# RWKV-7 triangular inverse rebuilt around direct diagonal-block DMAs and predicated merges, plus explicit activation-table preloads

A Trainium2 kernel in Tile, reviewed for correctness before it was run.

## The reference

~~~python
import math
import jax, jax.numpy as jnp
from jax import lax
import numpy as np
D_MODEL = 1024
BATCH = 1
SEQ = 512
DEPTH = 2
DEC_BATCH = 8
DEC_SEQ = 8
PAST_LEN = 4096
PAGE_SIZE = 128
N_BRANCH = 4
CHUNK = 64
NORM_EPS = 1e-6
MIN_FORGET = 1e-30
HG_H = 4
HG_DK = 64
HG_DV = 64
HG_W = HG_H * HG_DV
GLA_H = 4
GLA_DK = 32
GLA_DV = 64
GLA_RANK = 16
GLA_TAU = 16.0
GLA_W = GLA_H * GLA_DV
RW_H = 4
RW_N = 64
RW_W = RW_H * RW_N
RW_DECAY_RANK = 64
RW_A_RANK = 64
RW_G_RANK = 128
RW_COLS = 3 * RW_W + RW_DECAY_RANK + RW_A_RANK + RW_G_RANK
RW_LN_EPS = 64e-5
RET_H = 4
RET_DK = 64
RET_DV = 64
RET_W = RET_H * RET_DV
ROPE_BASE = 10000.0
BRANCH_W = HG_W
D_FF = 256 * (-(-(8 * D_MODEL) // (3 * 256)))
IN_WIDTHS = (HG_H * HG_DK, HG_H * HG_DK, HG_W, HG_W,
             GLA_H * GLA_DK, GLA_H * GLA_DK, GLA_W, GLA_RANK, GLA_W,
             RW_COLS,
             RET_H * RET_DK, RET_H * RET_DK, RET_W, RET_W,
             N_BRANCH * D_MODEL)
N_IN = sum(IN_WIDTHS)
RW_WIDTHS = (RW_W, RW_DECAY_RANK, RW_W, RW_W, RW_A_RANK, RW_G_RANK)
kernel_name = 'hybrid_hgrn2_gla_rwkv7_retnet_step'
def _split(t, widths):
    return jnp.split(t, [int(i) for i in np.cumsum(widths)[:-1]], axis=-1)
def _heads(t, n):
    return t.reshape(t.shape[:-1] + (n, t.shape[-1] // n))
def _rmsnorm(x, w):
    xf = x.astype(jnp.float32)
    y = xf * lax.rsqrt(jnp.mean(xf * xf, axis=-1, keepdims=True) + NORM_EPS)
    return (y * w.astype(jnp.float32)).astype(x.dtype)
def _head_rms(o):
    return o * lax.rsqrt(jnp.mean(o * o, axis=-1, keepdims=True) + NORM_EPS)
def _head_layernorm(o, w, b):
    mu = jnp.mean(o, axis=-1, keepdims=True)
    var = jnp.mean(jnp.square(o - mu), axis=-1, keepdims=True)
    return (o - mu) * lax.rsqrt(var + RW_LN_EPS) * w.reshape(o.shape[-2:]) + b.reshape(o.shape[-2:])
def _rotary(x, pos):
    half = x.shape[-1] // 2
    inv = ROPE_BASE ** (-jnp.arange(half, dtype=jnp.float32) / half)
    ang = pos[:, None] * inv[None, :]
    cos = jnp.cos(ang)[None, :, None, :]
    sin = jnp.sin(ang)[None, :, None, :]
    x1, x2 = x[..., :half], x[..., half:]
    return jnp.concatenate([x1 * cos - x2 * sin, x1 * sin + x2 * cos], axis=-1)
def gated_linear_attention_chunked(q, k, v, log_g, s0):
    B, L, H, _ = q.shape
    dv = v.shape[-1]
    C = math.gcd(L, CHUNK)
    n = L // C
    def to_chunks(t):
        return t.reshape(B, n, C, H, t.shape[-1]).transpose(1, 0, 3, 2, 4)
    causal = jnp.tril(jnp.ones((C, C), dtype=jnp.float32))[None, None, :, :, None]
    def step(S, inp):
        qb, kb, vb, gb = inp
        b = jnp.cumsum(gb, axis=2)
        diff = b[:, :, :, None, :] - b[:, :, None, :, :]
        decay = jnp.exp(jnp.where(causal > 0, diff, 0.0)) * causal
        scores = jnp.sum(qb[:, :, :, None, :] * kb[:, :, None, :, :] * decay, axis=-1)
        o = (jnp.einsum('bhts,bhsv->bhtv', scores, vb)
             + jnp.einsum('bhtk,bhkv->bhtv', qb * jnp.exp(b), S))
        b_last = b[:, :, -1:, :]
        S_new = (jnp.exp(b_last[:, :, 0, :])[..., None] * S
                 + jnp.einsum('bhsk,bhsv->bhkv', kb * jnp.exp(b_last - b), vb))
        return S_new, o
    S, o = lax.scan(step, s0.astype(jnp.float32),
                    (to_chunks(q), to_chunks(k), to_chunks(v), to_chunks(log_g)))
    o = o.transpose(1, 0, 3, 2, 4).reshape(B, L, H, dv)
    return o, S
def rwkv7_recurrence(r, log_w, k, v, kk, a, s0):
    def step(S, inp):
        r_t, lw_t, k_t, v_t, kk_t, a_t = inp
        kS = jnp.einsum('bhk,bhkv->bhv', kk_t, S)
        S = (jnp.exp(lw_t)[..., None] * S
             - (a_t * kk_t)[..., None] * kS[..., None, :]
             + k_t[..., None] * v_t[..., None, :])
        return S, jnp.einsum('bhk,bhkv->bhv', r_t, S)
    xs = (r.transpose(1, 0, 2, 3), log_w.transpose(1, 0, 2, 3), k.transpose(1, 0, 2, 3),
          v.transpose(1, 0, 2, 3), kk.transpose(1, 0, 2, 3), a.transpose(1, 0, 2, 3))
    S, o = lax.scan(step, s0.astype(jnp.float32), xs)
    return o.transpose(1, 0, 2, 3), S
def token_mixing(h, pos, states, lw):
    f32 = jnp.float32
    B, L, _ = h.shape
    s_hg, s_gla, s_rw, s_shift, s_ret = states
    proj = (h @ lw['w_in']).astype(f32)
    (hg_q, hg_f, hg_i, hg_g, gla_q, gla_k, gla_v, gla_a, gla_g, rw_cols,
     ret_q, ret_k, ret_v, ret_g, gate_logits) = _split(proj, IN_WIDTHS)
    lb = lw['hg_lb']
    forget = lb + (1.0 - lb) * jax.nn.sigmoid(hg_f)
    log_f = jnp.log(jnp.maximum(forget, MIN_FORGET))
    o_hg, n_hg = gated_linear_attention_chunked(
        _heads(jax.nn.silu(hg_q), HG_H), _heads(1.0 - forget, HG_H),
        _heads(hg_i, HG_H), _heads(log_f, HG_H), s_hg)
    o_hg = (_head_rms(o_hg) * lw['hg_norm_w']).reshape(B, L, HG_W) * jax.nn.silu(hg_g)
    log_a = jax.nn.log_sigmoid(gla_a @ lw['gla_wa2'] + lw['gla_ba']) / GLA_TAU
    o_gla, n_gla = gated_linear_attention_chunked(
        _heads(gla_q * GLA_DK ** -0.5, GLA_H), _heads(gla_k, GLA_H),
        _heads(gla_v, GLA_H), _heads(log_a, GLA_H), s_gla)
    o_gla = (_head_rms(o_gla) * lw['gla_norm_w']).reshape(B, L, GLA_W) * jax.nn.silu(gla_g)
    prev = jnp.concatenate([s_shift.astype(f32)[:, None, :], rw_cols[:, :-1]], axis=1)
    rw_mix = rw_cols + (prev - rw_cols) * lw['rw_mu']
    r, w_d, k, v, a_d, g_d = _split(rw_mix, RW_WIDTHS)
    log_w = -math.exp(-0.5) * jax.nn.sigmoid(lw['rw_w0'] + jnp.tanh(w_d) @ lw['rw_w2'])
    a = jax.nn.sigmoid(lw['rw_a0'] + a_d @ lw['rw_a2'])
    g = jax.nn.sigmoid(g_d) @ lw['rw_g2']
    kk = _heads(k * lw['rw_kk'], RW_H)
    kk = kk / jnp.maximum(jnp.sqrt(jnp.sum(kk * kk, axis=-1, keepdims=True)), 1e-12)
    k = k * (1.0 + (a - 1.0) * lw['rw_ka'])
    r_h, k_h, v_h = _heads(r, RW_H), _heads(k, RW_H), _heads(v, RW_H)
    o_rw, n_rw = rwkv7_recurrence(r_h, _heads(log_w, RW_H), k_h, v_h, kk, _heads(a, RW_H), s_rw)
    bonus = jnp.sum(r_h * k_h * lw['rw_rk'].reshape(RW_H, RW_N), axis=-1, keepdims=True) * v_h
    o_rw = (_head_layernorm(o_rw, lw['rw_ln_w'], lw['rw_ln_b']) + bonus).reshape(B, L, RW_W) * g
    q_r = _rotary(_heads(ret_q, RET_H), pos)
    k_r = _rotary(_heads(ret_k, RET_H), pos) * RET_DK ** -0.5
    log_gamma = jnp.log1p(-jnp.exp2(-5.0 - jnp.arange(RET_H, dtype=f32)))
    log_gamma = jnp.broadcast_to(log_gamma[:, None], (B, L, RET_H, 1))
    o_ret, n_ret = gated_linear_attention_chunked(q_r, k_r, _heads(ret_v, RET_H), log_gamma, s_ret)
    o_ret = _head_rms(o_ret).reshape(B, L, RET_W) * jax.nn.silu(ret_g)
    branches = jnp.stack([o_hg, o_gla, o_rw, o_ret], axis=2).astype(h.dtype)
    up = jnp.einsum('blnc,ncd->blnd', branches, lw['w_branch'])
    gates = jax.nn.sigmoid(gate_logits.reshape(B, L, N_BRANCH, D_MODEL))
    merged = jnp.sum(gates * up, axis=2).astype(h.dtype)
    y = merged @ lw['w_out']
    dt = h.dtype
    new_states = (n_hg.astype(dt), n_gla.astype(dt), n_rw.astype(dt),
                  rw_cols[:, -1].astype(dt), n_ret.astype(dt))
    return y, new_states
def decoder_layer(x, pos, states, lw):
    y, new_states = token_mixing(_rmsnorm(x, lw['attn_norm']), pos, states, lw)
    x = x + y.astype(x.dtype)
    h = _rmsnorm(x, lw['ffn_norm'])
    g, u = jnp.split(h @ lw['w_ffn_in'], 2, axis=-1)
    x = x + ((jax.nn.silu(g) * u) @ lw['w_ffn_out']).astype(x.dtype)
    return x, new_states
def setup_inputs(seed: int = 0) -> dict:
    key = jax.random.key(seed)
    keys = iter(jax.random.split(key, 40))
    def nrm(shape, scale):
        return scale * jax.random.normal(next(keys), shape, jnp.float32)
    return {
        'x_prompt': nrm((BATCH, SEQ, D_MODEL), 1.0),
        'x_sample': nrm((DEC_BATCH, DEC_SEQ, D_MODEL), 1.0),
        'state_hgrn': nrm((DEPTH, DEC_BATCH, HG_H, HG_DK, HG_DV), 0.5),
        'state_gla': nrm((DEPTH, DEC_BATCH, GLA_H, GLA_DK, GLA_DV), 0.5),
        'state_rwkv': nrm((DEPTH, DEC_BATCH, RW_H, RW_N, RW_N), 0.5),
        'state_rwkv_shift': nrm((DEPTH, DEC_BATCH, RW_COLS), 1.0),
        'state_ret': nrm((DEPTH, DEC_BATCH, RET_H, RET_DK, RET_DV), 0.5),
        'attn_norm_w': 1.0 + nrm((DEPTH, D_MODEL), 0.1),
        'w_in': nrm((DEPTH, D_MODEL, N_IN), D_MODEL ** -0.5),
        'hg_lb_logits': nrm((DEPTH, HG_H * HG_DK), 0.5),
        'hg_norm_w': 1.0 + nrm((DEPTH, HG_DV), 0.1),
        'gla_wa2': nrm((DEPTH, GLA_RANK, GLA_H * GLA_DK), GLA_RANK ** -0.5),
        'gla_ba': nrm((DEPTH, GLA_H * GLA_DK), 0.1),
        'gla_norm_w': 1.0 + nrm((DEPTH, GLA_DV), 0.1),
        'rw_mu': jax.random.uniform(next(keys), (DEPTH, RW_COLS), jnp.float32),
        'rw_w0': nrm((DEPTH, RW_W), 0.5),
        'rw_w2': nrm((DEPTH, RW_DECAY_RANK, RW_W), 0.1 * RW_DECAY_RANK ** -0.5),
        'rw_a0': nrm((DEPTH, RW_W), 0.1),
        'rw_a2': nrm((DEPTH, RW_A_RANK, RW_W), 0.1 * RW_A_RANK ** -0.5),
        'rw_g2': nrm((DEPTH, RW_G_RANK, RW_W), RW_G_RANK ** -0.5),
        'rw_kk': 0.85 + nrm((DEPTH, RW_W), 0.1),
        'rw_ka': 1.0 + nrm((DEPTH, RW_W), 0.1),
        'rw_rk': nrm((DEPTH, RW_W), 0.1),
        'rw_ln_w': 1.0 + nrm((DEPTH, RW_W), 0.1),
        'rw_ln_b': nrm((DEPTH, RW_W), 0.01),
        'w_branch': nrm((DEPTH, N_BRANCH, BRANCH_W, D_MODEL), BRANCH_W ** -0.5),
        'w_out': nrm((DEPTH, D_MODEL, D_MODEL), D_MODEL ** -0.5),
        'ffn_norm_w': 1.0 + nrm((DEPTH, D_MODEL), 0.1),
        'w_ffn_in': nrm((DEPTH, D_MODEL, 2 * D_FF), D_MODEL ** -0.5),
        'w_ffn_out': nrm((DEPTH, D_FF, D_MODEL), D_FF ** -0.5),
        'final_norm_w': 1.0 + nrm((D_MODEL,), 0.1),
    }
def reference(x_prompt, x_sample, state_hgrn, state_gla, state_rwkv, state_rwkv_shift, state_ret,
              attn_norm_w, w_in, hg_lb_logits, hg_norm_w, gla_wa2, gla_ba, gla_norm_w,
              rw_mu, rw_w0, rw_w2, rw_a0, rw_a2, rw_g2, rw_kk, rw_ka, rw_rk, rw_ln_w, rw_ln_b,
              w_branch, w_out, ffn_norm_w, w_ffn_in, w_ffn_out, final_norm_w):
    f32 = jnp.float32
    lb_p = jax.nn.softmax(hg_lb_logits.astype(f32), axis=0)
    lower_bounds = jnp.cumsum(lb_p, axis=0) - lb_p[0:1]
    Bp, Lp, _ = x_prompt.shape
    Ls = x_sample.shape[1]
    pos_p = jnp.arange(Lp, dtype=f32)
    pos_s = float(PAST_LEN) + jnp.arange(Ls, dtype=f32)
    dt = x_prompt.dtype
    zero_states = (jnp.zeros((Bp, HG_H, HG_DK, HG_DV), dt),
                   jnp.zeros((Bp, GLA_H, GLA_DK, GLA_DV), dt),
                   jnp.zeros((Bp, RW_H, RW_N, RW_N), dt),
                   jnp.zeros((Bp, RW_COLS), dt),
                   jnp.zeros((Bp, RET_H, RET_DK, RET_DV), dt))
    xp, xs = x_prompt, x_sample
    p_states, s_states = [], []
    for l in range(DEPTH):
        lw = {
            'attn_norm': attn_norm_w[l], 'w_in': w_in[l],
            'hg_lb': lower_bounds[l], 'hg_norm_w': hg_norm_w[l],
            'gla_wa2': gla_wa2[l], 'gla_ba': gla_ba[l], 'gla_norm_w': gla_norm_w[l],
            'rw_mu': rw_mu[l], 'rw_w0': rw_w0[l], 'rw_w2': rw_w2[l], 'rw_a0': rw_a0[l],
            'rw_a2': rw_a2[l], 'rw_g2': rw_g2[l], 'rw_kk': rw_kk[l], 'rw_ka': rw_ka[l],
            'rw_rk': rw_rk[l], 'rw_ln_w': rw_ln_w[l], 'rw_ln_b': rw_ln_b[l],
            'w_branch': w_branch[l], 'w_out': w_out[l],
            'ffn_norm': ffn_norm_w[l], 'w_ffn_in': w_ffn_in[l], 'w_ffn_out': w_ffn_out[l],
        }
        xp, sp = decoder_layer(xp, pos_p, zero_states, lw)
        xs, ss = decoder_layer(xs, pos_s, (state_hgrn[l], state_gla[l], state_rwkv[l],
                                           state_rwkv_shift[l], state_ret[l]), lw)
        p_states.append(sp)
        s_states.append(ss)
    y_prompt = _rmsnorm(xp, final_norm_w)
    y_sample = _rmsnorm(xs, final_norm_w)
    prompt_hgrn = jnp.stack([s[0] for s in p_states])
    prompt_gla = jnp.stack([s[1] for s in p_states])
    prompt_rwkv = jnp.stack([s[2] for s in p_states])
    prompt_rwkv_shift = jnp.stack([s[3] for s in p_states])
    prompt_ret = jnp.stack([s[4] for s in p_states])
    sample_hgrn = jnp.stack([s[0] for s in s_states])
    sample_gla = jnp.stack([s[1] for s in s_states])
    sample_rwkv = jnp.stack([s[2] for s in s_states])
    sample_rwkv_shift = jnp.stack([s[3] for s in s_states])
    sample_ret = jnp.stack([s[4] for s in s_states])
    return (y_prompt, y_sample,
            prompt_hgrn, prompt_gla, prompt_rwkv, prompt_rwkv_shift, prompt_ret,
            sample_hgrn, sample_gla, sample_rwkv, sample_rwkv_shift, sample_ret)
_drawn_inputs = setup_inputs
def setup_inputs(seed=0):
    import zlib
    import numpy as np
    out = dict(_drawn_inputs(seed))
    spreads = {}
    factors = {'rw_w2': 4.969, 'rw_ln_b': 8.0}
    for name, (base, spread) in spreads.items():
        noise = np.random.default_rng([zlib.crc32(name.encode()), seed]).standard_normal(out[name].shape)
        drawn = base * np.exp(spread * noise) if base else spread * noise
        out[name] = __import__('jax').numpy.asarray(drawn.astype(out[name].dtype))
    for name, factor in factors.items():
        out[name] = (out[name] * factor).astype(out[name].dtype)
    return out
~~~

## The kernel before

This version passed the check below.

Parts that the change does not touch are left out, as marked.

~~~python
import math
from contextlib import ExitStack
import numpy as np
import concourse.bass as bass
import concourse.tile as tile
from concourse import mybir
from concourse.masks import make_identity
F32 = mybir.dt.float32
F16 = mybir.dt.float16
I32 = mybir.dt.int32
AF = mybir.ActivationFunctionType
ALU = mybir.AluOpType
PSUM = bass.MemoryType.PSUM
ADD, SUB, MUL, MAX, MIN = ALU.add, ALU.subtract, ALU.mult, ALU.max, ALU.min
D = 1024
SEQ = 512
NS = 64
T = SEQ + NS
HW = T // 2
DEPTH = 2
DFF = 2816
KT = D // 128
WS = 256.0
HS = 64.0
AS = 16.0
PH = 1.0 / (WS * HS)
PA = 1.0 / (WS * AS)
RMS_EPS = 1e-6
LN_EPS = 64e-5
RWC = math.exp(-0.5)
C_RW = 64
C_GL = 128
GLA_TAU = 16.0
GW = 576
RINGS = {"u": 23, "e": 6, "gs": 6, "gt": 8, "gq": 5, "gd": 4, "rd": 2, "rs": 6, "r2": 4, "r1": 3, "rk": 2, "rq": 6, "w": 4}
SIZE = {"u": 2304, "e": 1152, "gs": 2304, "gt": 1152, "gq": 512, "gd": 4608, "rd": 4608, "rs": 2304, "r2": 2304, "w": 2304,
        "r1": 1024, "rk": 1536, "rq": 512}
PS = {"b": 4, "g": 2, "r": 2}
PACE = {"rw": ("rw", "g3", "g3", 140), "hg": ("hg", "g0", "g0", 64), "gl": ("gl", "rt", "g1", 64),
        "rt": ("rt", "g2", "g2", 30)}
COL_HG, COL_GLA, COL_RW, COL_RET, COL_GATE = 0, 1024, 1808, 2832, 3856
PARAMS = [("attn_norm_w", 8), ("ffn_norm_w", 8), ("rw_w0", 2), ("rw_a0", 2), ("rw_kk", 2), ("rw_ka", 2),
          ("rw_rk", 2), ("rw_ln_w", 2), ("rw_ln_b", 2), ("hg_lb_logits", 2), ("gla_ba", 1),
          ("hg_norm_w", 1), ("gla_norm_w", 1)]
PBASE = {}
# ... lines 46 to 49 left out
PFIN = _r
NPAR = _r + 8
CF = {}
CI = {}
def host_constants():
    f = []
    pos = 0
    def put(name, a):
        nonlocal pos
        a = np.asarray(a, np.float32).reshape(128, -1)
        CF[name] = (pos, a.shape[1])
        pos += a.shape[1]
        f.append(a)
    p = np.arange(128)
    h2 = p // 64
    put("ident", np.eye(128))
    put("ones", np.ones((128, 128)))
    same = (h2[:, None] == h2[None, :]).astype(np.float32)
    put("head", same)
    put("center", np.eye(128, dtype=np.float32) - same / 64.0)
    g = p // 32
    vv = np.arange(256) // 64
    put("gla_head", (g[:, None] == vv[None, :]).astype(np.float32))
    s = np.arange(64)
    tri_s = (s[:, None] < s[None, :]).astype(np.float32)
    tri_i = (s[:, None] <= s[None, :]).astype(np.float32)
    blk = (s[:, None] // 8 == s[None, :] // 8).astype(np.float32)
    put("rw_mp", np.tile(np.concatenate([tri_s, tri_i], 1), (2, 1)))
    put("rw_ms", np.tile(np.concatenate([tri_s * blk, tri_i * blk], 1), (2, 1)))
    s2 = np.arange(128) % 64
    for m in (16, 32):
        up = ((s2[:, None] // (2 * m) == s2[None, :] // (2 * m)) & (s2[:, None] // m % 2 == 0)
              & (s2[None, :] // m % 2 == 1)).astype(np.float32) * same
        put(f"rw_l{m}", up)
    put("diag16", (p[:, None] // 16 == p[None, :] // 16).astype(np.float32))
    c = np.arange(128)
    put("ret_mp", (c[:, None] <= c[None, :]).astype(np.float32))
    ms = np.zeros((128, 64), np.float32)
    ms[:64] = tri_i * blk
    put("ret_ms", ms)
    bm = np.zeros((128, 8), np.float32)
    bm[p, (p % 64) // 8] = 1.0
    put("bmask", bm)
    t = np.arange(128)
    put("scan64", np.tile((t % C_RW != 0).astype(np.float32), (128, 1)))
    put("scan8", np.tile((t[:64] % 8 != 0).astype(np.float32), (128, 1)))
    lg = np.log1p(-np.exp2(-5.0 - np.arange(4, dtype=np.float32))).astype(np.float64)
    gp = np.zeros((128, 4), np.float32)
    for j in range(2):
        gp[:, j] = np.exp(lg[2 * j + h2] * C_GL)
        gp[:, 2 + j] = np.exp(lg[2 * j + h2] * 8)
    put("ret_g", gp)
    half = 32
    inv = (np.float32(10000.0) ** (-np.arange(half, dtype=np.float32) / np.float32(half))).astype(np.float32)
    posv = np.concatenate([np.arange(SEQ), 4096 + np.tile(np.arange(8), 8)]).astype(np.float32)
    ang = (posv[:, None] * inv[None, :]).astype(np.float32).astype(np.float64)
    cos, sin = np.cos(ang).T, np.sin(ang).T
    inchunk = np.concatenate([np.arange(SEQ) % C_GL, np.tile(np.arange(8), 8)])
    rot = np.zeros((2, 128, 4, T), np.float32)
    ch = p % 64
    sg = np.where(ch < 32, -1.0, 1.0)
# ... lines 111 to 119 left out
    for m in (64, 32, 16, 8, 4, 2, 1):
        r = (u // m) * 2 * m + m
        tt = r + u % m
        ok = (c[:, None] // (2 * m) == tt[None, :] // (2 * m)) & (
            (c[:, None] < r[None, :]) | ((c[:, None] == r[None, :]) & (tt == r)[None, :]))
        lev.append(ok.astype(np.int32))
    return np.ascontiguousarray(np.concatenate(f, 1)), np.ascontiguousarray(rot), np.ascontiguousarray(
        np.stack(lev, 1))
LEVELS = (64, 32, 16, 8, 4, 2, 1)
# ... lines 129 to 150 left out
class Net:
    def __init__(self, ctx, tc, t):
        self.tc, self.nc, self.io = tc, tc.nc, t
        nc = self.nc
        def pool(name, bufs, **k):
            return ctx.enter_context(tc.tile_pool(name=name, bufs=bufs, **k))
# ... lines 157 to 162 left out
    def t(self, ring, shape, name, dt=F32):
        assert int(np.prod(shape[1:])) * (2 if dt == F16 else 4) <= SIZE[ring], (shape, name)
        return self.rings[ring].tile(list(shape), dt, tag=ring, name=name)
    def psum(self, ring, shape, name):
        return self.pss[ring].tile(list(shape), F32, tag="p" + ring, name=name)
    def cf(self, name):
        o, n = CF[name]
        return self.cst[:, o:o + n]
# ... lines 171 to 174 left out
    def wload(self, pieces, nk, ncols, rings=("w",)):
# ... lines 176 to 178 left out
        for g, k0 in enumerate(range(0, nk, step)):
            kn = min(step, nk - k0)
            n = kn * ncols
            raw = self.wp.tile([128, GW], F32, tag="raw", name="raw")
# ... lines 183 to 191 left out
            hl = parts.pop(0)
            nc.scalar.activation(hl[:, 0, :n], raw[:, :n], AF.Copy, scale=WS)
            nc.vector.scalar_tensor_tensor(hl[:, 1, :n], raw[:, :n], WS, hl[:, 0, :n], op0=MUL, op1=SUB)
            tiles.append(hl[:, :, :n].rearrange("p a (k c) -> p a k c", k=kn))
        return lambda k: (tiles[k // step][:, 0, k % step], tiles[k // step][:, 1, k % step])
    def gemm(self, ps, w, ks, c0, m, rhs, step=4):
        nc = self.nc
        for i, k in enumerate(ks):
            if i and i % step == 0:
                yield
            hi, lo = rhs(k)
            wh, wl = (a[:, c0:c0 + m] for a in w(k))
            nc.tensor.matmul(ps, wh, hi, start=i == 0, stop=False)
            nc.tensor.matmul(ps, wh, lo, start=False, stop=False)
            nc.tensor.matmul(ps, wl, hi, start=False, stop=i == len(ks) - 1)
    def split(self, out_hi, out_lo, src, scale=1.0):
        nc = self.nc
        nc.scalar.activation(out_hi, src, AF.Copy, scale=scale)
        if scale == 1.0:
            nc.vector.tensor_tensor(out_lo, src, out_hi, op=SUB)
        else:
            nc.vector.scalar_tensor_tensor(out_lo, src, scale, out_hi, op0=MUL, op1=SUB)
    def setup_x(self):
# ... lines 215 to 217 left out
        self.cst = cp.tile([128, ncf], F32, name="cst")
        self.pc = cp.tile([128, NPAR], F32, name="pc")
        self.eps = cp.tile([128, 2], F32, name="eps")
        self.xd = self.dr.tile([KT, 128, T], F32, name="xd")
# ... lines 222 to 260 left out
    def first_norm(self, half):
# ... lines 262 to 264 left out
        for c in range(3):
            if half == 0:
                self.squares(c)
            if c == 2:
# ... lines 269 to 272 left out
                d = self.t("e", [128, 3, 96], "xdg")[:96]
                nc.vector.tensor_tensor(d, self.ident[:96, None, :96].to_broadcast([96, 3, 96]),
                                        r[:, :, None].to_broadcast([96, 3, 96]), op=MUL)
            for q, a in enumerate(self.xt[3 * half + c]):
                ps = self.psum("b", [128, 4, 96], "xps")
# ... lines 278 to 281 left out
        rp = self.psum("g", [128, HW], "rps")
        nc.tensor.matmul(rp, self.cf("ones")[:96], d.rearrange("p c s -> p (c s)"), start=True, stop=True)
        self.x0 = getattr(self, "x0", []) + x0
        self.norm_tiles("attn_norm_w", 0, half, rp, [x0[k // 2][:, k % 2] for k in range(KT)], False)
    def setup(self):
        nc, t, cp = self.nc, self.io, self.cp
        rows = self.wp.tile([128, GW], F32, tag="raw", name="prow")[:, :128]
# ... lines 289 to 296 left out
        self.lev = cp.tile([128, 7, 64], I32, name="lev")
        self.smu = cp.tile([128, KT, 18], F32, name="smu")
# ... lines 299 to 328 left out
        self.nka = cp.tile([128, 4], F32, name="nka")
# ... lines 330 to 332 left out
        sm = cp.tile([128, 8, 2], F32, name="lbs")
        nc.vector.tensor_tensor(sm[:, 0], lg[:, 0], lg[:, 1], op=MAX)
        for l in range(2):
            nc.vector.tensor_tensor(sm[:, 1 + l], lg[:, l], sm[:, 0], op=SUB)
        nc.scalar.activation(sm[:, 1:3], sm[:, 1:3], AF.Exp)
        nc.vector.tensor_tensor(sm[:, 3], sm[:, 1], sm[:, 2], op=ADD)
# ... lines 339 to 341 left out
        self.lb = cp.tile([128, 2, 2, 2], F32, name="lb")
        nc.vector.tensor_tensor(self.lb[:, 0, 0], sm[:, 1], sm[:, 1], op=SUB)
        nc.vector.tensor_tensor(sm[:, 4], sm[:, 1], sm[:, 2], op=ADD)
        nc.vector.tensor_tensor(self.lb[:, 1, 0], sm[:, 4], sm[:, 1], op=SUB)
        nc.vector.tensor_scalar(self.lb[:, :, 1], self.lb[:, :, 0], -1.0, 1.0, op0=MUL, op1=ADD)
        self.qt = [cp.tile([128, 4, 64], F32, name=f"qt{i}") for i in range(3)]
        self.qg = [cp.tile([128, 4, 64], F32, name=f"qg{i}") for i in range(3)]
        self.qm = [cp.tile([128, 4, 128], F32, name=f"qm{i}") for i in range(2)]
        self.sc = [cp.tile([128, 4, 128], F32, name=f"sc{i}") for i in range(2)]
        self.scs = cp.tile([64, 4, 64], F32, name="scs")
        self.vz = [cp.tile([128, 2, 256], F32, name=f"vz{i}") for i in range(2)]
        self.kvb = [cp.tile([128, 2, 128], F32, name=f"kvb{i}") for i in range(2)]
        self.abk = [cp.tile([128, 128], F32, name=f"abk{i}") for i in range(2)]
        self.ab = cp.tile([128, 9, 2, 64], F32, name="rw_ab")
        self.ub = cp.tile([128, 9, 2, 64], F32, name="rw_ub")
        self.bb = [cp.tile([128, 2, 64], F32, name=f"rw_bb{i}") for i in range(2)]
        self.xb = cp.tile([128, 2, 64], F32, name="rw_xb")
        self.qb = [cp.tile([128, 2, 128], F32, name=f"rt_qb{i}") for i in range(2)]
        self.nkv = 0
        for a in [*self.kvb, *self.abk, self.ab, self.ub, *self.bb, self.xb, *self.qb, *self.qt, *self.qm,
                  *self.sc, self.scs, *self.vz]:
            nc.gpsimd.memset(a, 0.0)
        self.nq = self.nqg = self.nsc = self.nvz = 0
    def chunk_sums(self, out, x, mask):
        for t0 in range(0, T, 128):
            a = self.cf(mask) if t0 < SEQ else self.cf("scan8")
            ts = slice(t0, t0 + a.shape[1])
            self.nc.vector.tensor_tensor_scan(out[:, ts], a, x[:, ts], 0.0, op0=MUL, op1=ADD)
    def sq_acc(self, k, half, last=False):
        nc = self.nc
        hs = slice(half * HW, half * HW + HW)
        sq = self.t("e" if k else "rk", [128, HW], "sq")
        nc.scalar.activation(sq, self.x[k][:, hs], AF.Square)
        self.last = sq
        if k == 0:
            self.acc[half] = sq
        elif not last:
            nc.vector.tensor_tensor(self.acc[half], self.acc[half], sq, op=ADD)
    def rstd(self, half):
        nc = self.nc
        ps = self.psum("g", [128, HW], "rps")
        nc.tensor.matmul(ps, self.cf("ones"), self.acc[half], start=True, stop=True)
        r = self.t("e", [128, HW], "rstd")
        nc.scalar.activation(r, ps, AF.Ln, scale=1.0 / D, bias=self.eps[:, 0:1])
        nc.scalar.activation(r, r, AF.Exp, scale=-0.5)
        return r
    def norm_half(self, name, l, half, keep=False):
        nc = self.nc
        hs = slice(half * HW, half * HW + HW)
        if half == 0:
            self.h = [self.t("u", [128, 2, T], f"h{k}", F16) for k in range(KT)]
        self.norm_tiles(name, l, half, self.rstd(half), [x[:, hs] for x in self.x], keep)
    def norm_tiles(self, name, l, half, r, x, keep):
        nc = self.nc
        hs = slice(half * HW, half * HW + HW)
        for k in range(KT):
            o = x[k] if keep else self.t("e", [128, HW], "nrm")
            hi, lo = self.h[k][:, 0, hs], self.h[k][:, 1, hs]
            nc.vector.scalar_tensor_tensor(o, x[k], self.par(name, l, k), r, op0=MUL, op1=MUL)
            nc.scalar.copy(hi, o)
            (nc.gpsimd if k % 3 == 2 or l == half == 0 and k % 2 else nc.vector).tensor_tensor(lo, o, hi, op=SUB)
    def hl_rhs(self, tiles, half):
        hs = slice(half * HW, half * HW + HW)
        return lambda k: (tiles[k][:, 0, hs], tiles[k][:, 1, hs])
    def proj(self, w, c0, m, evac):
        for half in range(2):
            ps = self.psum("b", [128, HW], "pb")
            yield from self.gemm(ps[:m], w, range(KT), c0, m, self.hl_rhs(self.h, half))
            evac(ps[:m], half)
            yield
    def w_in(self, l, pieces, n):
        return self.wload([(self.io["w_in"][l][:, c:c + w], o, w) for c, o, w in pieces], KT, n, self.rings_in)
    def copy_evac(self, dst, scale):
        nc = self.nc
        def f(ps, half):
            nc.scalar.activation(dst[:, half * HW:half * HW + HW], ps, AF.Copy, scale=scale)
        return f
    def silu_evac(self, dst, scale):
        nc = self.nc
        def f(ps, half):
            hs = slice(half * HW, half * HW + HW)
            th = self.t("e", [128, HW], "th")
            pc = self.t("e", [128, HW], "pcp")
            nc.scalar.activation(th, ps, AF.Tanh, scale=0.5 * PH)
            nc.scalar.activation(pc, ps, AF.Copy, scale=0.5 * PH * scale)
            nc.vector.scalar_tensor_tensor(dst[:, hs], th, 1.0, pc, op0=ADD, op1=MUL)
        return f
    def head_rms_out(self, o, g, wcol, name):
        nc = self.nc
        out = [self.t("u", [128, 2, T], "bo", F16) for _ in range(2)]
        for j in range(2):
            sq = self.t("gs", [128, T], "hsq")
            nc.scalar.activation(sq, o[j], AF.Square)
            yield
            for t0, n in ((0, HW), (HW, HW)):
                ps = self.psum("g", [128, n], "hps")
                nc.tensor.matmul(ps, self.cf("head"), sq[:, t0:t0 + n], start=True, stop=True)
                nc.scalar.activation(sq[:, t0:t0 + n], ps, AF.Ln, scale=1.0 / 64, bias=self.eps[:, 0:1])
            nc.scalar.activation(sq, sq, AF.Exp, scale=-0.5)
            yield
            if wcol is None:
                nc.vector.tensor_tensor(o[j], o[j], sq, op=MUL)
            else:
                nc.vector.scalar_tensor_tensor(o[j], o[j], wcol, sq, op0=MUL, op1=MUL)
            nc.vector.tensor_tensor(o[j], o[j], g[j], op=MUL)
            self.split(out[j][:, 0], out[j][:, 1], o[j])
        self.bo[name] = out
# ... lines 449 to 469 left out
    def rw_units(self, l):
# ... lines 471 to 473 left out
        rw["sh"] = sh = self.gp.tile([128, KT, 9], F32, tag="rsh", name="rsh", bufs=1)
        def unit(name, i, k, pieces):
            def f():
# ... lines 477 to 486 left out
                nc.gpsimd.tensor_scalar(dst[:, 0:1], cur[:, 0:1], -1.0, None, op0=MUL)
                nc.gpsimd.tensor_tensor(ds_[:, :, 0], self.smu[:, k, 8 * l:8 * l + 8], cs[:, :, 0], op=SUB)
                nc.gpsimd.tensor_tensor(ds_[:, :, 1:], cs[:, :, :7], cs[:, :, 1:], op=SUB)
                nc.vector.tensor_tensor(dst[:, 1:SEQ], cur[:, 0:SEQ - 1], cur[:, 1:SEQ], op=SUB)
                mu = self.smu[:, k, 16 + l:17 + l]
                nc.vector.scalar_tensor_tensor(dst, dst, mu, cur, op0=MUL, op1=ADD)
                if name == "G":
                    if i == 0:
                        nc.scalar.activation(dst[0:64], dst[0:64], AF.Tanh)
                    else:
                        nc.scalar.activation(dst, dst, AF.Tanh, scale=0.5)
                        nc.scalar.activation(dst, dst, AF.Copy, scale=0.5, bias=0.5)
            return f
        return [unit("G", 0, 2, [(b + 256, 0, 64), (b + 832, 64, 64)]), unit("G", 1, 7, [(b + 896, 0, 128)]),
# ... lines 501 to 504 left out
    def rw_shift_out(self, l):
# ... lines 506 to 508 left out
        so = self.t("rq", [128, 128], "rsho")[:72]
        nc.scalar.copy(so, ps[:72, :])
        for k in range(KT):
            for dst, src, n in RW_TILES[k]:
# ... lines 513 to 515 left out
    def rw_lora(self, l):
        nc, t = self.nc, self.io
        lw = self.gp.tile([128, 3, 256], F32, tag="rlw", name="rlw", bufs=1)
# ... lines 519 to 524 left out
    def rw_lora_pair(self, l, j, lw, q, name):
        nc = self.nc
        G = self.rw["G"]
        dst = self.t("rs", [128, T], name)
        for half in range(2):
# ... lines 530 to 532 left out
            if q == 2:
                nc.scalar.activation(dst[:, hs], ps, AF.Copy)
            else:
                nc.scalar.activation(dst[:, hs], ps, AF.Tanh, scale=0.5,
                                     bias=self.par("rw_w0" if q == 0 else "rw_a0", l, j))
        if q < 2:
            nc.scalar.activation(dst, dst, AF.Copy, scale=0.5, bias=0.5)
        return dst
    def rw_gen(self, l):
# ... lines 542 to 545 left out
        for j in range(2):
            while rw["V"][j] is None:
                yield
            O, BN = yield from self.rwkv_pair(l, j, lw)
            sq = self.t("rs", [128, T], "rsq")
            part = (slice(0, HW), slice(HW, T))
            for hs in part:
                ps = self.psum("r", [128, HW], "cps")
                nc.tensor.matmul(ps, self.cf("center"), O[:, hs], start=True, stop=True)
                nc.scalar.activation(sq[:, hs], ps, AF.Square)
                nc.scalar.copy(O[:, hs], ps)
                yield
            for hs in part:
                ps = self.psum("r", [128, HW], "vps")
                nc.tensor.matmul(ps, self.cf("head"), sq[:, hs], start=True, stop=True)
                nc.scalar.activation(sq[:, hs], ps, AF.Ln, scale=1.0 / 64, bias=self.eps[:, 1:2])
            nc.scalar.activation(sq, sq, AF.Exp, scale=-0.5)
            GO = self.rw_lora_pair(l, j, lw, 2, "rw_g")
            yield
            o = self.t("u", [128, 2, T], "rw_bo", F16)
            nc.vector.scalar_tensor_tensor(O, O, self.par("rw_ln_w", l, j), sq, op0=MUL, op1=MUL)
            nc.vector.scalar_tensor_tensor(O, O, self.par("rw_ln_b", l, j), BN, op0=ADD, op1=ADD)
            nc.vector.scalar_tensor_tensor(O, O, AS, GO, op0=MUL, op1=MUL)
            self.split(o[:, 0], o[:, 1], O)
            out[j] = o
        self.rw_shift_out(l)
    def rwkv_pair(self, l, j, lw):
        nc = self.nc
        R, K, V = (self.rw[n][j] for n in "RKV")
        halves = [slice(0, HW), slice(HW, T)]
        def tmp(name):
            return self.t("rs", [128, T], name)
        def c9(a):
            return a.rearrange("p (c s) -> p c s", c=9)
        SG = self.rw_lora_pair(l, j, lw, 0, "rw_sg")
        yield
        A = self.rw_lora_pair(l, j, lw, 1, "rw_a")
        sq = tmp("ksq")
        nc.scalar.activation(sq, K, AF.Square, scale=self.par("rw_kk", l, j))
        rn = tmp("rn")
        yield
        for hs in halves:
            ps = self.psum("r", [128, HW], "kps")
            nc.tensor.matmul(ps, self.cf("head"), sq[:, hs], start=True, stop=True)
            nc.vector.tensor_scalar(rn[:, hs], ps, 1e-24 * 2.0 ** 30, None, op0=MAX)
        be = sq
        nc.scalar.activation(be, K, AF.Copy, scale=self.par("rw_kk", l, j))
        nc.scalar.activation(rn, rn, AF.Ln)
        nc.scalar.activation(rn, rn, AF.Exp, scale=-0.5)
        B = tmp("rb")
        self.chunk_sums(B, SG, "scan64")
        yield
        nc.vector.tensor_tensor(be, be, rn, op=MUL)
        bx = rn
        nc.gpsimd.tensor_tensor(bx, B, SG, op=SUB)
        e2 = tmp("re2")
        nc.scalar.activation(e2, B, AF.Exp, scale=-RWC)
# ... lines 603 to 609 left out
        BR = self.t("rd", [128, 9, 2, 64], "rw_br")
# ... lines 611 to 615 left out
        AB = self.ab
# ... lines 617 to 620 left out
        U = self.ub
        AR = tmp("rw_ar")
        for c0, n in ((0, 4), (4, 4), (8, 1)):
            yield
            mk = self.cf("rw_ms" if c0 == 8 else "rw_mp")
            ps = self.psum("r", [128, n, 2, 64], "gps")
            for i in range(n):
                nc.tensor.matmul(ps[:, i], AB[:, c0 + i].rearrange("p h s -> p (h s)"), BR[:, c0 + i],
                                 start=True, stop=True)
            for h in range(2):
                r = slice(64 * h, 64 * h + 64)
                nc.vector.tensor_tensor(U[r, c0:c0 + n, h], ps[r, :, 0],
                                        mk[r, None, 0:64].to_broadcast([64, n, 64]), op=MUL)
            nc.vector.tensor_tensor(c9(AR)[:, c0:c0 + n], ps[:, :, 1], mk[:, None, 64:128].to_broadcast([128, n, 64]),
                                    op=MUL)
        yield
# ... lines 637 to 641 left out
        BN = tmp("rw_bn")
# ... lines 643 to 645 left out
        for hs in halves:
            ps = self.psum("r", [128, HW], "bps")
            nc.tensor.matmul(ps, self.cf("head"), rk[:, hs], start=True, stop=True)
            nc.vector.tensor_tensor(BN[:, hs], ps, V[:, hs], op=MUL)
        nc.vector.tensor_tensor(kp, kp, e3, op=MUL)
        yield
        W = yield from inverse
        O = tmp("rw_o")
        S = None
        ahead = yield from self.rw_chunk(0, AB, BR, kp, V, O)
        sst = None
        for c in range(9):
# ... lines 658 to 662 left out
            else:
                S = yield from step
# ... lines 665 to 672 left out
    def rw_chunk(self, c, AB, BR, kp, V, O):
# ... lines 674 to 682 left out
        for h in range(2):
            r, q = slice(64 * h, 64 * h + 64), slice(64 * h, 64 * h + 64)
            nc.scalar.copy(kvb[r, 0, q], kp[r, cs])
            nc.scalar.copy(kvb[r, 1, q], V[r, cs])
            if bb is not None:
                nc.gpsimd.tensor_copy(bb[r, h], BR[r, c, 0])
        mk = self.cf("rw_ms" if samp else "rw_mp")
        ps = self.psum("r", [128, 2, 64], "gps2")
        nc.tensor.matmul(ps, kvb[:, 0], BR[:, c], start=True, stop=True)
        for h in range(2):
            r = slice(64 * h, 64 * h + 64)
            nc.vector.tensor_tensor(abk[r, r], ps[r, 0], mk[r, 0:64], op=MUL)
        ark = self.t("rq", [128, 64], "rw_ark")
        nc.vector.tensor_tensor(ark, ps[:, 1], mk[:, 64:128], op=MUL)
        yield
        tok = self.psum("r", [128, 3, 128], "tkp")
# ... lines 699 to 701 left out
        tk = self.t("rk", [128, 3, 128], "rtk")
        nc.scalar.copy(tk, tok)
        kt, vt = tk[:, 1], tk[:, 2]
        yield
# ... lines 706 to 708 left out
        xv = self.t("r1", [128, 2, 128], "rxv")
        nc.scalar.copy(xv, ps)
        op = self.psum("r", [128, 64], "o0p")
        nc.tensor.matmul(op, vt, ark, start=True, stop=True)
        nc.scalar.copy(O[:, cs], op)
        return tk, xv, bb
    def rw_step(self, l, j, c, ahead, W, BR, AR, eb, O, S, sst):
# ... lines 716 to 747 left out
        if not samp:
            sd = xv[:, 1]
            if S is not None:
                sd = self.t("rq", [128, 128], "rsd")
                nc.gpsimd.tensor_tensor(sd, S, xv[:, 1], op=ADD)
            nc.scalar.activation(sd, sd, AF.Copy, scale=eb[:, c:c + 1])
            np_ = self.psum("r", [128, 128], "nps")
            nc.tensor.matmul(np_, at, yn, start=True, stop=True)
# ... lines 756 to 762 left out
        if samp:
            bm = self.cf("bmask")
            ve, ye = self.t("r2", [128, 8, 64], "rve"), self.t("r2", [128, 8, 64], "rye")
            for dst, src in ((ve, vt), (ye, yn)):
                for h in range(2):
                    r = slice(64 * h, 64 * h + 64)
                    nc.gpsimd.tensor_tensor(dst[r], src[r, None, r].to_broadcast([64, 8, 64]),
                                            bm[r, :, None].to_broadcast([64, 8, 64]), op=MUL)
            np_ = self.psum("r", [128, 8, 64], "nps8")
            nc.tensor.matmul(np_, kt, ve, start=True, stop=False)
            nc.tensor.matmul(np_, at, ye, start=False, stop=True)
            so = self.t("r2", [128, 8, 64], "rw_sos")
            for h in range(2):
                r = slice(64 * h, 64 * h + 64)
                for b0 in (0, 4):
                    nc.vector.tensor_tensor(so[r, b0:b0 + 4], np_[r, b0:b0 + 4], sst[b0 // 4][r, :, r], op=ADD)
            nc.vector.tensor_tensor(so, so, eb[:, 8:16, None].to_broadcast([128, 8, 64]), op=MUL)
            self.store_state64("sample_rwkv", l, j, so)
        return S2
    def rwkv_inverse(self, U):
        nc = self.nc
        ub = U.rearrange("p c h s -> p c (h s)")
        dg = self.cf("diag16").rearrange("p (g t) -> p g t", t=16)
        W = self.t("rd", [128, 9, 128], "rw_w")
        nc.gpsimd.tensor_tensor(W, ub, self.cf("diag16")[:, None, :].to_broadcast([128, 9, 128]), op=MUL)
        uc = self.t("r2", [128, 9, 16], "rw_uc")
        nc.vector.tensor_reduce(uc, W.rearrange("p c (g t) -> p c t g", t=16), axis=mybir.AxisListType.X, op=ADD)
        d1 = self.dr.tile([8, 9, 16, 16], F32, tag="d1", name="rw_d1")
        d2 = self.dr.tile([8, 9, 16, 16], F32, tag="d2", name="rw_d2")
        for g in range(8):
            nc.sync.dma_start(out=d1[g].rearrange("c s t -> s c t"), in_=uc[16 * g:16 * g + 16])
        pp = self.t("r1", [72, 16, 16], "rw_pp")
        nc.sync.dma_start(out=pp, in_=d1.rearrange("g c s t -> (g c) s t"))
        wp = self.t("r1", [72, 16, 16], "rw_wp")
        wf = wp.rearrange("p s t -> p (s t)")
        nc.gpsimd.memset(wf, 0.0)
        nc.gpsimd.memset(wf[:, 0:256:17], 1.0)
        yield
        pr = self.t("r1", [72, 16, 16], "rw_pr")
        for k in range(15, 0, -1):
            n = 16 - k
            x = pr[:, :k, :n]
            nc.vector.tensor_tensor(x, pp[:, :k, k:k + 1].to_broadcast([72, k, n]),
                                    wp[:, k:k + 1, k:].to_broadcast([72, k, n]), op=MUL)
            nc.vector.tensor_tensor(wp[:, :k, k:], wp[:, :k, k:], x, op=SUB)
            if k % 2 == 0:
                yield
        nc.sync.dma_start(out=d2.rearrange("g c s t -> (g c) s t"), in_=wp)
        wc = self.t("r2", [128, 9, 16], "rw_wc")
        for g in range(8):
            nc.sync.dma_start(out=wc[16 * g:16 * g + 16], in_=d2[g].rearrange("c s t -> s c t"))
        n = 4
        def part(c0, m):
            mu = self.t("r2", [128, n, 128], "imu")
            nc.vector.tensor_tensor(mu, ub[:, c0:c0 + n], self.cf(f"rw_l{m}")[:, None, :].to_broadcast([128, n, 128]),
                                    op=MUL)
            return mu
        mu = part(0, 16)
        for _ in range(3):
            yield
        nc.vector.tensor_tensor(W.rearrange("p c (g t) -> p c g t", t=16),
                                wc[:, :, None, :].to_broadcast([128, 9, 8, 16]),
                                dg[:, None].to_broadcast([128, 9, 8, 16]), op=MUL)
        for c0 in (0, 4):
            w0 = W[:, c0:c0 + n]
            w = w0
            for m in (16, 32):
                tt = self.t("r2", [128, n, 128], "itt")
                nc.vector.transpose(tt.rearrange("p c s -> p (c s)"), w.rearrange("p c s -> p (c s)"))
                yield
                ps = self.psum("r", [128, n, 128], "ixp")
                for i in range(n):
                    nc.tensor.matmul(ps[:, i], mu[:, i], tt[:, i], start=True, stop=True)
                xx = self.t("r2", [128, n, 128], "ixx")
                nc.scalar.copy(xx, ps)
                if m == 16:
                    mu = part(c0, 32)
                elif c0 == 0:
                    mu = part(4, 16)
                yield
                ps = self.psum("r", [128, n, 128], "iyp")
                for i in range(n):
                    nc.tensor.matmul(ps[:, i], xx[:, i], w[:, i], start=True, stop=True)
                w2 = self.t("r2", [128, n, 128], "iw") if m == 16 else w0
                nc.vector.tensor_tensor(w2, w, ps, op=SUB)
                w = w2
                yield
        return W
    def gla_core(self, l, q, k, v, lg, nt, load, result):
        nc = self.nc
        hpt = 4 // nt
        dk = 128 // hpt
        B = lg
        d0 = self.t("gq", [128, nt, 12], "gd0")
        for j in range(nt):
            self.chunk_sums(B[:, j], lg[:, j], "ones")
            nc.gpsimd.tensor_tensor(d0[:, j, 0:4], q[:, j, 0:SEQ:128], k[:, j, 0:SEQ:128], op=MUL)
            nc.gpsimd.tensor_tensor(d0[:, j, 4:12], q[:, j, SEQ:T:8], k[:, j, SEQ:T:8], op=MUL)
            yield
        dp = self.psum("g", [128, 2, 12], "gdp")
        for j in range(2):
            if nt == 2:
                nc.tensor.matmul(dp[:, j], self.cf("head"), d0[:, j], start=True, stop=True)
            else:
                nc.tensor.matmul(dp[:, j], self.cf("gla_head")[:, 128 * j:128 * j + 128], d0[:, 0],
                                 start=True, stop=True)
        dv = self.t("gq", [128, 2, 12], "gdv")
# ... lines 870 to 872 left out
        O = [self.t("gs", [128, T], "gl_o") for _ in range(2)]
        vw = 256 // nt
        S = None
        for c in range(5):
# ... lines 877 to 906 left out
            QH = self.t("gt", [128, nt, n], "gl_qh")
            KH = self.t("gt", [128, nt, n], "gl_kh")
# ... lines 909 to 913 left out
            nc.vector.tensor_tensor(KH.rearrange("p j (c s) -> p j c s", s=w),
                                    bb[:, :, :, w - 1:w].to_broadcast([128, nt, n // w, w]), bb, op=SUB)
            nc.scalar.activation(KH, KH, AF.Exp)
            if samp:
# ... lines 918 to 936 left out
            for j in range(2):
                nc.scalar.copy(O[j][:, ts], ops[:, j, :n])
            if not samp:
                kv = self.psum("g", [128, nt, vw], "gkv")
                S2 = self.t("gt", [128, nt, vw], "gs")
                for j in range(nt):
                    rhs = vz[:, j] if nt == 2 else vz.rearrange("p j a -> p (j a)")
                    rhs = rhs.rearrange("p (g a b) -> p g a b", a=4, b=64)[:, :, 0::3]
                    nc.tensor.matmul(kv[:, j], kh[:, j], rhs, start=True, stop=True)
                bm = self.cf("head") if nt == 2 else self.cf("gla_head")
                nc.vector.tensor_tensor(S2, kv, bm[:, None, :].to_broadcast([128, nt, vw]), op=MUL)
                if S is not None:
                    for j in range(nt):
                        nc.vector.scalar_tensor_tensor(S2[:, j], S[:, j], eb[:, j, 0:1], S2[:, j],
                                                       op0=MUL, op1=ADD)
                S = S2
            yield
        for j in range(nt):
            self.sample_out(O[j:j + hpt // 2], sst, qz[:, hpt * j:hpt * j + hpt])
            so = self.t("gs", [128, 8, 64], "gl_sos")
            nc.gpsimd.tensor_tensor(so, sst, eb[:, j, :, None].to_broadcast([128, 8, 64]), op=MUL)
            yield
            nc.vector.tensor_tensor(so, so, self.sample_kv(kh, vs, range(j, j + hpt // 2)), op=ADD)
# ... lines 960 to 971 left out
    def gla_level(self, q, qm, k, B, nt, ts, n, m):
# ... lines 973 to 976 left out
        E = self.t("gt", [128, nt, n], f"le{nt}")
# ... lines 978 to 1057 left out
    def hg_units(self, l):
# ... lines 1059 to 1078 left out
        def forget(i):
            F, K = hg["f"][:, i], hg["k"][:, i]
# ... lines 1081 to 1087 left out
        def logs(i):
            forget(i)
            F = [hg["f"][:, j] for j in range(2)]
# ... lines 1091 to 1107 left out
    def hg_gen(self, l):
# ... lines 1109 to 1112 left out
        O, S = res
# ... lines 1114 to 1124 left out
    def gl_units(self, l):
# ... lines 1126 to 1128 left out
        def u_a():
# ... lines 1130 to 1137 left out
            LG = gl["lg"] = self.t("u", [128, 1, T], "gl_lg")
# ... lines 1139 to 1170 left out
    def gl_gen(self, l):
# ... lines 1172 to 1174 left out
        O, S = res
# ... lines 1176 to 1209 left out
    def rt_gen(self, l):
        nc = self.nc
        Q, K, V = (self.rt[n] for n in "qkv")
        O = [self.t("gs", [128, T], "rt_o") for _ in range(2)]
        gam = self.cf("ret_g")
        S = None
        for c in range(5):
# ... lines 1217 to 1243 left out
            if not samp:
# ... lines 1245 to 1254 left out
                S = S2
# ... lines 1256 to 1320 left out
    def last_gates(self, l):
        nc, t = self.nc, self.io
        pairs = [(q, bi, name, m) for q, bi, name in ((2, 3, "rt"), (3, 2, "rw")) for m in range(0, KT, 2)]
        def load(bi, m):
            c = COL_GATE + 1024 * bi + 128 * m
            a = []
            for i in range(4):
                r = [128, 4, 128]
                a.append(self.t("w", r, "sraw") if i % 2 else self.wp.tile([128, GW], F32, tag="raw", name="raw")[
# ... lines 1330 to 1389 left out
    def out_proj(self, l):
        nc, t = self.nc, self.io
        def weights(m, rings):
            return self.wload([(t["w_out"][l][:, 128 * m:128 * m + 128], 0, 128)], KT, 128, rings)
        def part(m, w, half):
            ps = self.psum("b", [128, HW], "ob")
            run(self.gemm(ps, w, range(KT), 0, 128, self.hl_rhs(self.mh, half)))
# ... lines 1397 to 1518 left out
    def strassen(self, w, t, prep, ps3, ring, then=None):
# ... lines 1520 to 1532 left out
        def b(o, hs):
            return lambda k: (self.h[k + o][:, 0, hs], self.h[k + o][:, 1, hs])
        def tt(i):
            return lambda k: t(i, k)
        def plus(a, p, name, op=ADD):
# ... lines 1538 to 1554 left out
    def ffn(self, l):
# ... lines 1556 to 1573 left out
        def load(m):
            q = []
            for o in (0, DFF):
# ... lines 1577 to 1582 left out
                for i in range(2):
                    if o and i:
                        a = self.t("w", [128, 4, 128], "sraw")
                    else:
                        a = self.wp.tile([128, GW], F32, tag="raw", name="raw")[:, :512].rearrange("p (k c) -> p k c", k=4)
# ... lines 1588 to 1697 left out
RW_TILES = [[(0, 0, 128)], [(0, 128, 128)], [(0, 256, 64), (64, 832, 64)], [(0, 320, 128)], [(0, 448, 128)],
            [(0, 576, 128)], [(0, 704, 128)], [(0, 896, 128)]]
INS = ["x_prompt", "x_sample", "state_hgrn", "state_gla", "state_rwkv", "state_rwkv_shift", "state_ret",
# ... lines 1701 to 1703 left out
OUTS = [("y_prompt", (1, 512, 1024)), ("y_sample", (8, 8, 1024)),
# ... lines 1705 to 1711 left out
def kernel(**inputs):
# ... lines 1713 to 1718 left out
    aps = {n: nc.dram_tensor("in_" + n, a.shape, mybir.dt.from_np(a.dtype), kind="ExternalInput").ap()
           for n, a in arrays.items()}
    for n, s in OUTS:
        aps[n] = nc.dram_tensor("out_" + n, s, F32, kind="ExternalOutput").ap()
# ... lines 1723 to 1727 left out
~~~

## The change

The inverse of the unit upper-triangular chunk matrices should take fewer VectorE and GpSimd passes. The 16x16 diagonal blocks of `ub` go straight to DRAM by DMA, and their inverses land straight in a zeroed `W`. The 16 and 32 merge levels multiply by the unmasked `ub`, negate on ScalarE during evacuation, and write only the wanted blocks with `copy_predicated`, in place. Separately, `table()` places activation-table loads ahead of the Ln/Exp sections, pinned in program order, so that the loads overlap waiting.

~~~diff
--- before.py
+++ after.py
@@ -80,9 +80,8 @@
     for m in (16, 32):
         up = ((s2[:, None] // (2 * m) == s2[None, :] // (2 * m)) & (s2[:, None] // m % 2 == 0)
               & (s2[None, :] // m % 2 == 1)).astype(np.float32) * same
         put(f"rw_l{m}", up)
-    put("diag16", (p[:, None] // 16 == p[None, :] // 16).astype(np.float32))
     c = np.arange(128)
     put("ret_mp", (c[:, None] <= c[None, :]).astype(np.float32))
     ms = np.zeros((128, 64), np.float32)
     ms[:64] = tri_i * blk
@@ -376,11 +375,14 @@
         if k == 0:
             self.acc[half] = sq
         elif not last:
             nc.vector.tensor_tensor(self.acc[half], self.acc[half], sq, op=ADD)
+    def table(self, name="natural_log_exp_and_others"):
+        self.tc.keep_in_program_order(self.nc.scalar.preload_act_table_set(name))
     def rstd(self, half):
         nc = self.nc
         ps = self.psum("g", [128, HW], "rps")
+        self.table()
         nc.tensor.matmul(ps, self.cf("ones"), self.acc[half], start=True, stop=True)
         r = self.t("e", [128, HW], "rstd")
         nc.scalar.activation(r, ps, AF.Ln, scale=1.0 / D, bias=self.eps[:, 0:1])
         nc.scalar.activation(r, r, AF.Exp, scale=-0.5)
@@ -389,9 +391,11 @@
         nc = self.nc
         hs = slice(half * HW, half * HW + HW)
         if half == 0:
             self.h = [self.t("u", [128, 2, T], f"h{k}", F16) for k in range(KT)]
-        self.norm_tiles(name, l, half, self.rstd(half), [x[:, hs] for x in self.x], keep)
+        r = self.rstd(half)
+        self.table("silu_and_others" if keep else "exp_and_others")
+        self.norm_tiles(name, l, half, r, [x[:, hs] for x in self.x], keep)
     def norm_tiles(self, name, l, half, r, x, keep):
         nc = self.nc
         hs = slice(half * HW, half * HW + HW)
         for k in range(KT):
@@ -432,8 +436,9 @@
         for j in range(2):
             sq = self.t("gs", [128, T], "hsq")
             nc.scalar.activation(sq, o[j], AF.Square)
             yield
+            self.table()
             for t0, n in ((0, HW), (HW, HW)):
                 ps = self.psum("g", [128, n], "hps")
                 nc.tensor.matmul(ps, self.cf("head"), sq[:, t0:t0 + n], start=True, stop=True)
                 nc.scalar.activation(sq[:, t0:t0 + n], ps, AF.Ln, scale=1.0 / 64, bias=self.eps[:, 0:1])
@@ -554,8 +559,9 @@
                 nc.tensor.matmul(ps, self.cf("center"), O[:, hs], start=True, stop=True)
                 nc.scalar.activation(sq[:, hs], ps, AF.Square)
                 nc.scalar.copy(O[:, hs], ps)
                 yield
+            self.table()
             for hs in part:
                 ps = self.psum("r", [128, HW], "vps")
                 nc.tensor.matmul(ps, self.cf("head"), sq[:, hs], start=True, stop=True)
                 nc.scalar.activation(sq[:, hs], ps, AF.Ln, scale=1.0 / 64, bias=self.eps[:, 1:2])
@@ -583,8 +589,9 @@
         sq = tmp("ksq")
         nc.scalar.activation(sq, K, AF.Square, scale=self.par("rw_kk", l, j))
         rn = tmp("rn")
         yield
+        self.table("natural_log")
         for hs in halves:
             ps = self.psum("r", [128, HW], "kps")
             nc.tensor.matmul(ps, self.cf("head"), sq[:, hs], start=True, stop=True)
             nc.vector.tensor_scalar(rn[:, hs], ps, 1e-24 * 2.0 ** 30, None, op0=MAX)
@@ -781,17 +788,15 @@
         return S2
     def rwkv_inverse(self, U):
         nc = self.nc
         ub = U.rearrange("p c h s -> p c (h s)")
-        dg = self.cf("diag16").rearrange("p (g t) -> p g t", t=16)
         W = self.t("rd", [128, 9, 128], "rw_w")
-        nc.gpsimd.tensor_tensor(W, ub, self.cf("diag16")[:, None, :].to_broadcast([128, 9, 128]), op=MUL)
-        uc = self.t("r2", [128, 9, 16], "rw_uc")
-        nc.vector.tensor_reduce(uc, W.rearrange("p c (g t) -> p c t g", t=16), axis=mybir.AxisListType.X, op=ADD)
+        nc.gpsimd.memset(W, 0.0)
         d1 = self.dr.tile([8, 9, 16, 16], F32, tag="d1", name="rw_d1")
         d2 = self.dr.tile([8, 9, 16, 16], F32, tag="d2", name="rw_d2")
         for g in range(8):
-            nc.sync.dma_start(out=d1[g].rearrange("c s t -> s c t"), in_=uc[16 * g:16 * g + 16])
+            b = slice(16 * g, 16 * g + 16)
+            nc.sync.dma_start(out=d1[g].rearrange("c s t -> s c t"), in_=ub[b, :, b])
         pp = self.t("r1", [72, 16, 16], "rw_pp")
         nc.sync.dma_start(out=pp, in_=d1.rearrange("g c s t -> (g c) s t"))
         wp = self.t("r1", [72, 16, 16], "rw_wp")
         wf = wp.rearrange("p s t -> p (s t)")
@@ -807,46 +812,31 @@
             nc.vector.tensor_tensor(wp[:, :k, k:], wp[:, :k, k:], x, op=SUB)
             if k % 2 == 0:
                 yield
         nc.sync.dma_start(out=d2.rearrange("g c s t -> (g c) s t"), in_=wp)
-        wc = self.t("r2", [128, 9, 16], "rw_wc")
         for g in range(8):
-            nc.sync.dma_start(out=wc[16 * g:16 * g + 16], in_=d2[g].rearrange("c s t -> s c t"))
+            b = slice(16 * g, 16 * g + 16)
+            nc.sync.dma_start(out=W[b, :, b], in_=d2[g].rearrange("c s t -> s c t"))
         n = 4
-        def part(c0, m):
-            mu = self.t("r2", [128, n, 128], "imu")
-            nc.vector.tensor_tensor(mu, ub[:, c0:c0 + n], self.cf(f"rw_l{m}")[:, None, :].to_broadcast([128, n, 128]),
-                                    op=MUL)
-            return mu
-        mu = part(0, 16)
         for _ in range(3):
             yield
-        nc.vector.tensor_tensor(W.rearrange("p c (g t) -> p c g t", t=16),
-                                wc[:, :, None, :].to_broadcast([128, 9, 8, 16]),
-                                dg[:, None].to_broadcast([128, 9, 8, 16]), op=MUL)
         for c0 in (0, 4):
-            w0 = W[:, c0:c0 + n]
-            w = w0
+            w = W[:, c0:c0 + n]
             for m in (16, 32):
                 tt = self.t("r2", [128, n, 128], "itt")
                 nc.vector.transpose(tt.rearrange("p c s -> p (c s)"), w.rearrange("p c s -> p (c s)"))
                 yield
                 ps = self.psum("r", [128, n, 128], "ixp")
                 for i in range(n):
-                    nc.tensor.matmul(ps[:, i], mu[:, i], tt[:, i], start=True, stop=True)
+                    nc.tensor.matmul(ps[:, i], ub[:, c0 + i], tt[:, i], start=True, stop=True)
                 xx = self.t("r2", [128, n, 128], "ixx")
-                nc.scalar.copy(xx, ps)
-                if m == 16:
-                    mu = part(c0, 32)
-                elif c0 == 0:
-                    mu = part(4, 16)
+                nc.scalar.activation(xx, ps, AF.Copy, scale=-1.0)
                 yield
                 ps = self.psum("r", [128, n, 128], "iyp")
                 for i in range(n):
                     nc.tensor.matmul(ps[:, i], xx[:, i], w[:, i], start=True, stop=True)
-                w2 = self.t("r2", [128, n, 128], "iw") if m == 16 else w0
-                nc.vector.tensor_tensor(w2, w, ps, op=SUB)
-                w = w2
+                mk = self.cf(f"rw_l{m}").bitcast(I32)
+                nc.vector.copy_predicated(w, mk[:, None, :].to_broadcast([128, n, 128]), ps)
                 yield
         return W
     def gla_core(self, l, q, k, v, lg, nt, load, result):
         nc = self.nc
~~~

## The check

The check is the build for the chip, then a run in the instruction-level simulator with its race detector on. The run must end, and the outputs must be finite and agree with the reference within bounds. The ways it can end:

A. it passes
B. a data race: two accesses to the same memory (SBUF, PSUM or DRAM) that nothing orders, a PSUM bank conflict among them
C. a semaphore race: a wait that different increments can meet, or an increment or clear that is not ordered with a wait and can change what the wait sees
D. deadlock or hang: instructions wait on each other for ever, whether the build finds the cycle, the simulator stops, or the run times out
E. NaN or inf turns up in an output or on the way
F. wrong values: finite, but they differ from the reference by more than the check allows
G. a read of memory that was never written or still holds another tile's data, or an access out of bounds
H. the build refuses the kernel: no space, an operand or instruction that the hardware rules do not allow, or a check of the builder such as low-precision accumulation
I. the chip stops the program with an error

## The review, before the run

**Algebra of the merge (largest numerical risk).** Let W be block diagonal with blocks of m.
- The first matmul gives `ub`ᵀ·`tt` = Uᵀ·Wᵀ = (WU)ᵀ, `scale=-1.0` negates it, and the second gives −W·U·W.
- On block (a,b) this is −W_aa·U_ab·W_bb, because W has no other blocks in row a or column b. The old masked `mu` gave the same value there.
- `rw_l16` selects even-to-odd 16-blocks inside a 32-block, and `rw_l32` does the same one level up. Both carry `* same`, so heads do not mix.
- The old result there was 0 − WUW, so overwriting equals subtracting. Diagonal blocks lie outside the mask and survive.

**Transpose.** The Trainium skill's VectorE page says the DVE transposes independent 32x32 blocks. At m=16 and m=32, W is nonzero only inside diagonal 32-blocks, so `tt` is the full Wᵀ. The in-place `w` keeps this, since `rw_l32` is applied after the last transpose of that group.

**Diagonal extraction.** The old `uc[p,c,t]` was `ub[p, c, 16*(p//16)+t]`. `ub[b, :, b]` is [16, 9, 16] with the same elements, and `d1[g]` rearranged is also [16, 9, 16]. The return path into `W[b, :, b]` matches too. Innermost runs are contiguous (16 fp32), and partitions come from dim 0.

**Uninitialised reads.** `nc.gpsimd.memset(W, 0.0)` covers all 9x128 columns before the eight DMAs. `self.ub` is cleared in `setup`, and only same-head quarters are written, so the unmasked stationary operand has finite zeros elsewhere. Chunk 8 is not merged; its 8x8 structure lies inside the 16-blocks and arrives by DMA.

**Ordering.** Each of these is an access to a Tile-managed tile:
- memset, DMAs into `W`, transpose, matmuls, then `copy_predicated`;
- `ub` writes before DMA and PE reads, and those reads before the next pair's writes;
- `wp` to `d2`, then `d2` to `W`.

No manual semaphore or critical section is involved.

**PSUM.** `[128, 4, 128]` fp32 is exactly one 2 KiB bank. Each of the four matmuls is a complete group on disjoint columns, as before. `copy_predicated` takes one PSUM tensor input; the mask is in SBUF.

**Predicate.** fp32 1.0 read as int32 is 0x3F800000, nonzero, and 0.0 is zero. Sizes match, so the broadcast to [128, 4, 128] fits `w` and `ps`. `self.lev` is already an I32 mask table, which suggests an established predicated path, though its use is in omitted lines.

**Slots.** `r2` loses `uc`, `wc`, every `mu` and `iw`; only `tt` and `xx` remain in the inverse, over 4 slots. `rd` keeps the order `BR`, `W` with 2 slots. The memset can run earlier than the old product, but not before `BR` gets its slot. Removing `diag16` shrinks the constants, and offsets follow `CF`. The visible code has no other user of it.

**Activation tables.** A wrong set would matter, since the Trainium skill's ScalarE page says a missing function gives wrong results without a fault. The same page says the compiler puts a load before every activation that needs one. `table("natural_log")` followed by `AF.Exp` therefore costs another load, not correctness, provided the preload only adds to that pass.

**Least trusted place.** This is `keep_in_program_order(self.nc.scalar.preload_act_table_set(name))`. The API and the names `silu_and_others` and `natural_log` are not shown elsewhere. The pin also limits how ScalarE work may move past it among interleaved generators. That could deadlock only if the earlier build needed such a move to free a slot. The visible ring users allocate in an order that is feasible as written: `hsq` is used and dropped per `j`, and `rstd` uses one `e` tile.

Chances: A 81%, B 2%, C 1%, D 5%, E 1%, F 3%, G 1%, H 5%, I 1%.
Forecast: A.

## The result

The version passed the check. It also gave the right result on a Trainium2 chip.

## Why

The pass and the right result on the chip fit what the visible code gives. No run with a part left out is shown, so the reasons below come from reading.

**Merge algebra.** The first matmul takes `ub[:, c0 + i]` as stationary operand and `tt[:, i]` as moving operand, which gives UᵀWᵀ = (WU)ᵀ. The evacuation `nc.scalar.activation(xx, ps, AF.Copy, scale=-1.0)` negates it exactly. The second matmul then gives −WUW.

W is block diagonal with blocks of size m, so block (a,b) of that product is −W_aa·U_ab·W_bb. The unmasked `ub` adds only terms multiplied by a zero of W, or results outside the mask. The old code subtracted the same value from a zero, so `copy_predicated` onto the masked blocks gives the same numbers. With the overwrite in place and the minus sign left out, every block merged at m = 16 would have had the wrong sign.

**Mask.** `rw_l{m}` covers even-to-odd blocks of size m inside one block of 2m, and `* same` keeps it within a head. Diagonal blocks are untouched, and the products that the unmasked `ub` leaves elsewhere in `ps` are not written. A plain copy of `ps` into `w` would have destroyed the diagonal inverses.

**Transpose.** `nc.vector.transpose` works on separate 32x32 blocks, as the Trainium skill's page "VectorE: DVE Perf Modes" states. When it runs, W is nonzero only inside diagonal blocks of 16 (first trip over m) or 32 (second trip). The block-wise transpose is therefore the full one. A third level with m = 64 in the same pattern would break this.

**Zeros.** The DMAs fill only the eight diagonal 16x16 squares of each chunk in `W`. The rest comes from `nc.gpsimd.memset(W, 0.0)`. Without it the transpose and matmuls would read memory never written, which the simulator fills with NaN, or bytes of an earlier tile in the slot, which it refuses. `ub` is now a whole matmul operand, so its cross-head quarters must be finite, as they already had to be for the old products with the masks. `setup` clears `self.ub`, and `U[r, c0:c0 + n, h]` writes only the same-head quarters.

**Order.** The writes to `W` are the memset, then the DMA `W[b, :, b]` from `d2`. After them come the transpose, the matmul that reads `w[:, i]`, and `copy_predicated` onto `w`. These are all accesses to one Tile-tracked tile, so Tile derives the waits. The in-place update needs the second matmul to finish reading `w`; the wait for `ps` covers the same matmuls. The old code also wrote `w0` at m = 32, but its matmuls there read `iw`; writing the tile that the same level's matmuls read is new.

**Layout.** `ub[b, :, b]` is [16, 9, 16], the same elements that the mask and the reduction put into `uc[16 * g:16 * g + 16]`. Both ends of each of the eight DMAs into `d1`, and of the eight into `W`, have that shape.

**Slots.** In ring `r2` the inverse now uses only `itt` and `ixx`; `rw_uc`, `rw_wc`, `imu` and `iw` are gone. Ring `rd` still takes `rw_br` and then `rw_w`. The change takes tiles out of `r2` and adds none to either ring.

**Activation tables.** `table("natural_log")` in `rwkv_pair` stands ahead of an `AF.Ln` and then `AF.Exp` on `rn`. The Trainium skill's page "ScalarE: Activation LUTs" says that a function missing from the active set gives wrong values without a fault, and that the compiler back end puts a load before each activation that needs one. If that pass still acts beside explicit preloads, a poorly chosen set costs time only. The right result on the chip is consistent with this.

**Not settled.** Beyond the one sentence under The change, no text shown describes `preload_act_table_set` or `keep_in_program_order`. The passing check shows that their names and use are accepted and that no deadlock arose here, but not how much ordering slack was left. Whether any table load was saved is not shown, and neither is any timing.

## On a chip

A simulator pass alone leaves open whether the right activation set is in place at each `AF.Ln` and `AF.Exp`, because the Trainium skill's ScalarE page says the chip writes plausible wrong numbers without a fault when it is not; whether the simulator models this is not shown. Here the run on a Trainium2 chip also gave the right result, which closes the question for this kernel and these inputs.

## The review in hindsight

The forecast was right. The deciding step was the block argument: "On block (a,b) this is −W_aa·U_ab·W_bb, because W has no other blocks in row a or column b." Together with the remark that the old result there was 0 − WUW, it shows that dropping the masked `mu` and overwriting instead of subtracting changes no value. The checks of the 32x32 transpose, the memset and the cleared `self.ub` closed further ways to get wrong values or NaN.

One place was closed more loosely than the rest. The review names `keep_in_program_order(self.nc.scalar.preload_act_table_set(name))` as least trusted. It then says a deadlock could arise "only if the earlier build needed such a move to free a slot" and checks only `hsq` and `rstd`. Five places call `table()`. The two in the RWKV path, among rings `rs` and `r`, were not walked, and neither was the interleaving of the generators. The 5% kept for D was a fair reflection of that; the check settled it, not the argument.

## What to carry to other kernels

When a masked operand is replaced by an unmasked one and the mask moves to the write, work out the product block by block. Check that every value outside the mask is both finite and discarded. When a reduction or full product is replaced by DMAs into part of a tile, find the write that fills the rest. A block-wise transpose equals the full one while the nonzeros stay inside the 32x32 blocks on the diagonal, so check the order of transpose and update at each level.
